# A change to a kernel

A Trainium2 kernel in raw Bass. Each change is traced through the code before it is run; then its result is given, and at the end why.

## The inputs

From the reference program:

~~~python
D_MODEL = 1024
BATCH = 1
SEQ = 512
DEPTH = 1
HEAD_DIM = 64
DIFF_HEADS = 4
DIFF_VDIM = 2 * HEAD_DIM
DIFF_WIDTH = DIFF_HEADS * DIFF_VDIM
DIL_HEADS = 4
DIL_WIDTH = DIL_HEADS * HEAD_DIM
DIL_WINDOWS = (128, 512, 2048)
DIL_DILATIONS = (1, 4, 16)
DIL_NKEYS = DIL_WINDOWS[0] // DIL_DILATIONS[0] + 1
MEM_HEADS = 4
MEM_WIDTH = MEM_HEADS * HEAD_DIM
N_MEM = 256
D_MIX = DIFF_WIDTH + DIL_WIDTH + MEM_WIDTH
C_DIFF_Q = 0
C_DIFF_K = C_DIFF_Q + DIFF_WIDTH
C_DIFF_V = C_DIFF_K + DIFF_WIDTH
C_DIL_Q = C_DIFF_V + DIFF_WIDTH
C_DIL_K = C_DIL_Q + DIL_WIDTH
C_DIL_V = C_DIL_K + DIL_WIDTH
C_MEM_Q = C_DIL_V + DIL_WIDTH
D_IN = C_MEM_Q + MEM_WIDTH
Q_BLOCK = 128
DIL_Q_BLOCK = 64
N_EXPERTS = 32
TOP_K = 4
D_FF = D_MODEL
SWIGLU_ALPHA = 1.702
SWIGLU_LIMIT = 7.0
MOE_BLOCK = 256
NORM_EPS = 1e-5
kernel_name = "hymba_diff_dilated_mem_moe_block"
_drawn_inputs = setup_inputs
def setup_inputs(seed: int = 0) -> dict:
    key = jax.random.key(seed)
    ks = jax.random.split(key, 18)
    f32 = jnp.float32
    def nrm(k, shape, scale):
        return jax.random.normal(k, shape, f32) * scale
    return {
        "x": nrm(ks[0], (BATCH, SEQ, D_MODEL), 1.0),
        "mem": nrm(ks[1], (BATCH, N_MEM, D_MODEL), 1.0),
        "attn_norm_g": 1.0 + nrm(ks[2], (DEPTH, D_MODEL), 0.02),
        "mem_norm_g": 1.0 + nrm(ks[3], (DEPTH, D_MODEL), 0.02),
        "w_in": nrm(ks[4], (DEPTH, D_MODEL, D_IN), D_MODEL ** -0.5),
        "diff_lambda_qk": nrm(ks[5], (DEPTH, 4, HEAD_DIM), 0.1),
        "diff_subln_g": 1.0 + nrm(ks[6], (DEPTH, DIFF_VDIM), 0.02),
        "w_mem_kv": nrm(ks[7], (DEPTH, D_MODEL, 2 * MEM_WIDTH), D_MODEL ** -0.5),
        "w_out": nrm(ks[8], (DEPTH, D_MIX, D_MODEL), D_MIX ** -0.5),
        "ffn_norm_g": 1.0 + nrm(ks[9], (DEPTH, D_MODEL), 0.02),
        "w_router": nrm(ks[10], (DEPTH, D_MODEL, N_EXPERTS), D_MODEL ** -0.5),
        "b_router": nrm(ks[11], (DEPTH, N_EXPERTS), 0.01),
        "w_gate_up": nrm(ks[12], (DEPTH, N_EXPERTS, D_MODEL, 2 * D_FF), D_MODEL ** -0.5),
        "b_gate_up": nrm(ks[13], (DEPTH, N_EXPERTS, 2 * D_FF), 0.01),
        "w_down": nrm(ks[14], (DEPTH, N_EXPERTS, D_FF, D_MODEL), D_FF ** -0.5),
        "b_down": nrm(ks[15], (DEPTH, N_EXPERTS, D_MODEL), 0.01),
        "final_norm_g": 1.0 + nrm(ks[16], (D_MODEL,), 0.02),
    }
def setup_inputs(seed=0):
    import zlib
    import numpy as np
    out = dict(_drawn_inputs(seed))
    spreads = {}
    factors = {'mem_norm_g': 6.366,
     'b_gate_up': 23.871,
     'b_down': 27.567,
     'final_norm_g': 8.171,
     'diff_lambda_qk': 3.029,
     'diff_subln_g': 6.07,
     'ffn_norm_g': 3.053,
     'b_router': 4.22}
    for name, (base, spread) in spreads.items():
        noise = np.random.default_rng([zlib.crc32(name.encode()), seed]).standard_normal(out[name].shape)
        drawn = base * np.exp(spread * noise) if base else spread * noise
        out[name] = __import__('jax').numpy.asarray(drawn.astype(out[name].dtype))
    for name, factor in factors.items():
        out[name] = (out[name] * factor).astype(out[name].dtype)
    return out
~~~

## The kernel

This version passes the check below. Parts that the changes do not touch are left out, as marked.

~~~python
import math
from contextlib import ExitStack
import numpy as np
import concourse.bass as bass
from concourse import mybir
F32 = mybir.dt.float32
F32R = mybir.dt.float32r
I32 = mybir.dt.int32
U32 = mybir.dt.uint32
ALU = mybir.AluOpType
ACT = mybir.ActivationFunctionType
AX_X = mybir.AxisListType.X
P = 128
D = 1024
KT = D // P
S = 512
NT = S // P
MEM = 256
DH = 64
HEADS = 4
DIL = ((128, 1), (512, 4), (2048, 16))
E = 32
# ... lines 23 to 25 left out
ALPHA = 1.702
# ... lines 27 to 29 left out
SCALE = DH ** -0.5
NEG = -1e30
UC = 512
HALF = KT // 2 * UC
# ... lines 34 to 36 left out
ROWS = S + P
# ... lines 38 to 53 left out
def constants():
# ... lines 55 to 60 left out
    for t in range(NT):
        c[:, C_TOK + t] = t * P + p + 1
    c[:, C_IDLE] = S + p + 1
# ... lines 64 to 79 stand in the diff
    x_rows = x.rearrange("b (t p) d -> p (b t) d", p=P)
    mem_rows = mem.rearrange("b (t p) d -> p (b t) d", p=P)
    out_rows = out.rearrange("b (t p) d -> p (b t) d", p=P)
    h_dram = nc.dram_tensor("normed_rows", (S, D), F32).ap()
    sum_dram = nc.dram_tensor("sum_rows", (ROWS, D), F32).ap()
    def weight_columns(w, c):
# ... lines 86 to 91 stand in the diff
        def sb(name, shape, dt):
            return ctx.enter_context(nc.sbuf_tensor(name, shape, dt))
        def sem(name):
            return ctx.enter_context(nc.semaphore(name))
        raw = sb("raw", [P, 6, HALF], F32)
        w_hi = sb("w_hi", [P, 4, HALF], F32R)
        w_lo = sb("w_lo", [P, 4, HALF], F32R)
        R = sb("turned", [P, 2 * KT * S], F32R)
        F = sb("arena", [P, 15360], F32)
        cst = sb("cst", [P, N_CONST], F32)
        gains = sb("gains", [P, 3 * KT + 1], F32)
        stat = sb("stat", [P, 8, 8], F32)
        nrm = sb("nrm", [P, 4, 16], F32)
# ... lines 105 to 111 stand in the diff
        iota = cst[:, C_IOTA:C_IOTA + P]
        g_attn, g_mem, g_ffn = (gains[:, i * KT:(i + 1) * KT] for i in range(3))
        g_mix = gains[:, 3 * KT:3 * KT + 1]
# ... lines 115 to 120 stand in the diff
        gain_rows = F[0:3 * KT + 1, 14592:14592 + P]
        qk = F[:, 0:7168].rearrange("p (i s) -> p i s", i=14)
        dil_v = F[:, 7168:8192].rearrange("p (t n) -> p t n", t=NT)
        mem_v = F[:, 8192:8704].rearrange("p (t n) -> p t n", t=2)
        mem_k = F[:, 8704:9216].rearrange("p (t n) -> p t n", t=2)
# ... lines 126 to 133 stand in the diff
        w_rt = F[:, 10240:10496].rearrange("p (k e) -> p k e", k=KT)
        at = [10496]
        def small(n):
# ... lines 137 to 176 left out
        g_final = F[:, 9728:10752]
        hx, lx = (R[:, i * D:(i + 1) * D].rearrange("p (k s) -> p k s", k=KT) for i in (0, 1))
        ha, la = (R[:, i * D:(i + 1) * D].rearrange("p (k s) -> p k s", k=KT) for i in (2, 3))
        bias = R[:, 4 * D:7 * D]
        pick = R[:, 7 * D:7 * D + P]
        pick_y = R[:, 7 * D + P:7 * D + 2 * P]
        gains_turned, gains_ready = sem("gains_turned"), sem("gains_ready")
        const_in, gains_in, mem_in, x_in, pos_in, lam_in_s = (
            sem(n) for n in ("const_in", "gains_in", "mem_in", "x_in", "pos_in", "lam_in_s"))
        raw_in = [sem(f"raw_in{i}") for i in range(6)]
        hi_ready, lo_ready, half_used = sem("hi_ready"), sem("lo_ready"), sem("half_used")
        dve_seq = sem("dve_seq")
        squares = sem("squares")
        normed = sem("normed")
        turn_in, turn_hi, turn_lo = sem("turn_in"), sem("turn_hi"), sem("turn_lo")
        proj_in, proj_out = sem("proj_in"), sem("proj_out")
# ... lines 193 to 201 stand in the diff
        top_ready, gates_e = sem("top_ready"), sem("gates_e")
        gather_go, scatter_go = sem("gather_go"), sem("scatter_go")
        chosen_ready, rank_in, hot_ready, tab_in, tab_ready = (
            sem(n) for n in ("chosen_ready", "rank_in", "hot_ready", "tab_in", "tab_ready"))
        bias_in_s, bias_ready = sem("bias_in_s"), sem("bias_ready")
        idx_ready, h_in, y_sent, x1_sent = (sem(n) for n in ("idx_ready", "h_in", "y_sent", "x1_sent"))
        xtp_done, xhi_ready, xlo_ready = sem("xtp_done"), sem("xhi_ready"), sem("xlo_ready")
        atp_done, ahi_ready, alo_ready = sem("atp_done"), sem("ahi_ready"), sem("alo_ready")
        pick_ready, pick_y_ready, ybias_done = sem("pick_ready"), sem("pick_y_ready"), sem("ybias_done")
        gu_done, up_ready, prod_ready, sig_ready, act_ready = (
            sem(n) for n in ("gu_done", "up_ready", "prod_ready", "sig_ready", "act_ready"))
        y_free = sem("y_free")
        gf_in, fin_in, fin_out = sem("gf_in"), [sem(f"fin_in{t}") for t in range(NT)], sem("fin_out")
        out_sent = sem("out_sent")
        tasks = attention_tasks()
        real = {t: i for i, t in enumerate(t for t in tasks if t and t[0] != "mix")}
        turned = {t: i for i, t in enumerate(t for t in tasks if t)}
        by_turn = list(turned)
# ... lines 220 to 233 stand in the diff
        for u in (1, 2, 3, 4):
            TILES += [(u, 512, False, 0, t * P) if u == 3 else (u, S, True, t * P, 0) for t in range(NT)]
# ... lines 236 to 255 stand in the diff
            else:
                eng.wait_ge(proj_in, sum(not t[5] for t in TILES[:n + 1]))
        GU, DN = KT, KT // 2
# ... lines 259 to 262 left out
        def _(sp):
            sp.dma_start(mr, mem_rows).then_inc(mem_in, 16)
            sp.dma_start(cst[:, :], const).then_inc(const_in, 16)
            for i, g in enumerate((attn_norm_g, mem_norm_g, ffn_norm_g)):
# ... lines 267 to 273 stand in the diff
            first_phase(1)
            sp.dma_start(xr, x_rows).then_inc(x_in, 16)
            for half in range(2, 2 * PHASE_A_UNITS):
                if half >= 4:
                    sp.wait_ge(lo_ready, half - 3)
# ... lines 279 to 286 stand in the diff
                sp.dma_start(raw[:, i % 6, :].rearrange("p (e n) -> p e n", e=1),
                             gu_dram[bass.ds(e, 1), :, k, :]
                             .rearrange("e p n -> p e n")).then_inc(raw_in[i % 6], 16)
            def down(e, j, i, free):
                sp.wait_ge(lo_ready, free)
# ... lines 292 to 294 left out
            for k in range(4):
                gate_up(0, k, k, 13 + k)
            sp.wait_ge(mix_lo, 2 * NT)
# ... lines 298 to 305 stand in the diff
            gate_up(0, 6, 6, 17)
            gate_up(0, 7, 7, 18)
            sp.wait_ge(tab_ready, 1)
            loops = sp.value_load(loops_i[0:1, :], min_val=E - 1, max_val=MAX_LOOPS)
            with sp.Fori(1, loops + 1) as b:
                before, e = (sp.value_load(exp_i[0:1, bass.ds(b + i, 1)], min_val=0, max_val=E - 1)
# ... lines 312 to 314 left out
                for j in range(DN):
                    down(before, j, 2 * GU + j, b * 12 + (7 + GU + j))
            e = sp.value_load(exp_i[0:1, bass.ds(loops, 1)], min_val=0, max_val=E - 1)
            for j in range(DN):
# ... lines 319 to 328 stand in the diff
        def _(pool):
            pool.dma_start(lam_in, diff_lambda_qk.to_broadcast([P, 4, DH])).then_inc(lam_in_s, 16)
            pool.wait_ge(exp_done, NR)
            pool.dma_start(w_rt, w_router[0].rearrange("(k p) e -> p k e", p=P)).then_inc(router_in, 16)
# ... lines 333 to 339 stand in the diff
                pool.dma_start(F[i * E:(i + 1) * E, 2 * FF:3 * FF], b_down[0]).then_inc(bias_in_s, 16)
            pool.wait_ge(tab_ready, 1)
            pool.wait_ge(rows_out, 16 * NT)
            pool.dma_start(g_final, final_norm_g.unsqueeze(0).to_broadcast([P, D])).then_inc(gf_in, 16)
# ... lines 344 to 354 left out
            def scatter(b, n_idx):
                copied, rows, sent = pool.snap(n_idx), pool.snap(b + 2), pool.snap(b * 16 + 16)
# ... lines 357 to 371 left out
        def _(a):
# ... lines 373 to 383 left out
            def mean_square(src, col):
                a.activation(junk, src, ACT.Square, scale=1.0 / math.sqrt(D),
                             accum_out=nrm[:, 0, col:col + 1]).then_inc(squares, 1)
# ... lines 387 to 394 left out
            for k in range(KT):
                a.wait_ge(turn_in, k + 1)
                a.activation(act_hi[:, k, 0:MEM], psum[k][:, 0:MEM], ACT.Copy,
                             scale=g_mem[:, k:k + 1]).then_inc(turn_hi, 1)
# ... lines 399 to 407 left out
            def proj_evac(n, dst, width):
                wait_tile(a, n)
                a.activation(dst, psum[proj_bank(n)][:, 0:width], ACT.Copy).then_inc(proj_out, 1)
# ... lines 411 to 414 left out
            for k in range(KT):
                a.wait_ge(turn_in, KT + k + 1)
                a.activation(act_hi[:, k, :], psum[k][:, :], ACT.Copy,
                             scale=g_attn[:, k:k + 1]).then_inc(turn_hi, 1)
            n = 4
            dsts = [(qk[:, i, :], S) for i in range(8)] + [(diff_v[:, t, :], 512) for t in range(NT)]
            dsts += [(qk[:, 8 + i, :], S) for i in range(4)]
            dsts += [(dil_v[:, t, :], 256) for t in range(NT)] + [(qk[:, 12 + i, :], S) for i in range(2)]
            for n in range(4, N_DENSE):
                if n % 4 == 0:
                    hi_a(n // 2 + 2)
# ... lines 426 to 433 stand in the diff
                if t is not None:
# ... lines 435 to 441 stand in the diff
                    else:
# ... lines 443 to 450 stand in the diff
                    st = stat[:, r % 8, :]
                    n = n_keys(t)
                    a.wait_ge(max_done, r + 1)
# ... lines 454 to 471 stand in the diff
                    a.wait_ge(ht_in, i + 1)
                    if t >= 2:
                        a.wait_ge(lg_in, t - 1)
                    a.activation(hT[:, t % 2, 4 * q:4 * q + 4, :],
                                 psum[i % 4][:, :].rearrange("p (k s) -> p k s", k=4), ACT.Copy).then_inc(ht_out, 1)
                hi_m(t)
            a.wait_ge(top_ready, 1)
            for t in range(NT):
                a.activation(gate_e[:, t, :], top[:, t, 0:TOPK], ACT.Exp, bias=ntop[:, t:t + 1],
                             accum_out=gate_s[:, t:t + 1]).then_inc(gates_e, 1)
            def turn_x(q, n):
                a.wait_ge(xtp_done, n)
                a.activation(hx[:, 4 * q:4 * q + 4, :],
                             psum[6 + q][:, :].rearrange("p (k s) -> p k s", k=4), ACT.Copy).then_inc(xhi_ready, 1)
# ... lines 486 to 489 left out
            def sigmoid(n):
                a.wait_ge(prod_ready, n)
                a.activation(sig_t, gu_psum[:, :].rearrange("p (i two) -> p two i", two=2)[:, 0, :], ACT.Sigmoid,
                             scale=ALPHA).then_inc(sig_ready, 1)
            def y_out(used, column, sent):
                a.wait_ge(half_used, used)
                a.wait_ge(y_sent, sent)
                for c in range(2):
                    ins = a.activation(y_row[:, c * 512:(c + 1) * 512], psum[4 + c][:, :], ACT.Copy,
                                       scale=gate_t[:, column])
# ... lines 500 to 527 left out
            turn_act(0, b + 1)
            turn_act(1, b + 1)
            y_out(b * 12 + (16 + GU + DN), bass.ds(b, 1), b * 16 + 16)
# ... lines 531 to 537 stand in the diff
            def link(ins):
# ... lines 539 to 546 stand in the diff
                for _ in range(3):
                    link(v.scalar_tensor_tensor(out=t1, in0=y, scalar=-0.5, in1=y, op0=ALU.mult, op1=ALU.mult))
                    link(v.tensor_tensor(t2, t1, ms, ALU.mult))
                    link(v.scalar_tensor_tensor(out=y, in0=t2, scalar=1.5, in1=y, op0=ALU.add, op1=ALU.mult))
            def lo(half, slot, raw_ap):
                v.wait_ge(hi_ready, half + 1)
                v.tensor_tensor(w_lo[:, slot, :], raw_ap, w_hi[:, slot, :].bitcast(F32),
                                ALU.subtract).then_inc(lo_ready, 1)
            def lo_a(half):
                lo(half, half % 4, raw[:, half % 4, :])
            def lo_m(i, b=None):
                half = 16 + i
# ... lines 559 to 588 left out
            for k in range(KT):
                v.wait_ge(turn_hi, KT + k + 1)
# ... lines 591 to 596 left out
            def soft(t):
                r = real[t]
                st = stat[:, r % 8, :]
# ... lines 600 to 625 stand in the diff
                p1, p2 = probs[:, r % 2, 0, 0:n], probs[:, r % 2, 1, 0:n]
                link(v.tensor_scalar(p1, p1, st[:, 6:7], None, ALU.mult))
                v.scalar_tensor_tensor(out=p1, in0=p2, scalar=st[:, 7:8], in1=p1, op0=ALU.mult,
                                       op1=ALU.add).then_inc(prob_ready, 1)
            mixes = [0]
            def finish(t):
                if t[0] == "mix":
# ... lines 633 to 639 stand in the diff
                                           op1=ALU.subtract).then_inc(mix_lo, 1)
# ... lines 641 to 682 stand in the diff
            v.wait_ge(router_in, 32)
            v.wait_ge(g_row_in, 16)
# ... lines 685 to 691 stand in the diff
                link(v.tensor_copy(lg[:, t, :], psum[4 + t][:, 0:E]))
                link(v.max(top[:, t, :], lg[:, t, :]))
                link(v.max_index(top_i[:, t, :], top[:, t, :], lg[:, t, :]))
                if t < NT - 1:
                    lo_m(t)
            v.tensor_scalar(ntop, top[:, :, 0], -1.0, None, ALU.mult).then_inc(top_ready, 1)
# ... lines 698 to 702 left out
            v.tensor_tensor(chosen, chosen, picked[:, :, 3, :], ALU.add).then_inc(chosen_ready, 1)
# ... lines 704 to 833 left out
            turn_act(1, b * 2 + 2)
            v.wait_ge(gf_in, 16)
# ... lines 836 to 842 stand in the diff
            def three(bank, a, b, first=False, last=False):
                pe.matmul(bank, a[0], b[0], start=first, stop=False)
                pe.matmul(bank, a[0], b[1], start=False, stop=False)
                return pe.matmul(bank, a[1], b[0], start=False, stop=last)
            def w_part(slot, c0, c1):
                return w_hi[:, slot, c0:c1], w_lo[:, slot, c0:c1]
            def project(n, part=None):
                u, width, turned_out, c0, s0, is_last = TILES[n]
                bank = psum[proj_bank(n)][:, 0:width]
                for k in range(KT) if part is None else range(part * (KT // 2), (part + 1) * (KT // 2)):
                    half = 2 * u + k // 4
                    at0 = k % 4 * UC + c0
                    if k % 4 == 0:
                        pe.wait_ge(lo_ready, half + 1)
                    if turned_out:
                        ins = three(bank, w_part(half % 4, at0, at0 + P),
                                    (act_hi[:, k, s0:s0 + width], act_lo[:, k, s0:s0 + width]), k == 0, k == KT - 1)
                    else:
                        ins = three(bank, (act_hi[:, k, s0:s0 + P], act_lo[:, k, s0:s0 + P]),
                                    w_part(half % 4, at0, at0 + width), k == 0, k == KT - 1)
                    if is_last and k == 3:
# ... lines 864 to 882 stand in the diff
            pe.wait_ge(gains_ready, 1)
            pe.wait_ge(normed, 2)
            for k in range(KT):
# ... lines 886 to 888 left out
            pe.wait_ge(turn_lo, KT)
# ... lines 890 to 892 left out
            pe.wait_ge(proj_out, 4)
# ... lines 894 to 897 left out
            pe.wait_ge(turn_lo, 2 * KT)
            for n in range(4, N_DENSE):
                if n >= 8:
                    pe.wait_ge(proj_out, n - 3)
                project(n)
            pe.wait_ge(proj_out, N_DENSE)
            for i in range(ALL_STEPS):
                t = task(i)
# ... lines 906 to 968 stand in the diff
            pe.wait_ge(router_in, 32)
            for t in range(NT):
# ... lines 971 to 984 left out
            for t in range(NT):
                bank = psum[0][:, t * E:(t + 1) * E]
# ... lines 987 to 1075 left out
def kernel(**inputs):
# ... lines 1077 to 1083 left out
    for name, a in given.items():
        arrays[f"in_{name}_dram"] = a
        args.append(nc.dram_tensor(f"in_{name}_dram", a.shape, mybir.dt.from_np(a.dtype), kind="ExternalInput").ap())
    args.append(nc.dram_tensor("out_0_dram", (1, S, D), F32, kind="ExternalOutput").ap())
# ... lines 1088 to 1090 left out
~~~

## The check

Each version is built for the chip and then run in the instruction-level simulator with its race detector on. The run must end, and the outputs must be finite and agree with the reference within bounds. A version can fail by a data race, a semaphore race, a deadlock, NaN or inf, wrong values, a read of memory that it has not written, or a refusal by the build. The simulator fills memory that was never written with NaN and refuses most reads of bytes that still belong to an earlier tile.

## Change 1, to the kernel above

~~~diff
--- before.py
+++ after.py
@@ -64,16 +64,13 @@
     c[:, C_ROWMOD] = np.where(p < 2 * E, p % E, -1)
     return c
 def attention_tasks():
-    tasks = [("diff", h, qb) for qb in range(NT) for h in range(HEADS)]
-    late = []
-    for qb in range(NT):
-        heads = [(kind, h, qb) for kind in ("dil", "mem") for h in range(HEADS)]
-        if qb == 0:
-            tasks += heads[:2] + [("mix", 0, t) for t in range(NT)] + heads[2:]
-        else:
-            tasks += heads[:1] + late + heads[1:]
-        late = [("mix", 1, qb)]
-    return tasks + [None] + late
+    diff = [("diff", h, qb) for qb in range(NT) for h in range(HEADS)]
+    short = [[(kind, p, qb) for kind in ("dil", "mem") for p in range(2)] for qb in range(NT)]
+    tasks = diff[:14] + [("mix", 0, 0), ("mix", 0, 1)] + diff[14:] + [("mix", 0, 2)]
+    tasks += short[0][:2] + [("mix", 0, 3)] + short[0][2:]
+    for qb in range(1, NT):
+        tasks += short[qb][:1] + [("mix", 1, qb - 1)] + short[qb][1:]
+    return tasks + [None, ("mix", 1, NT - 1)]
 def hymba_layer(nc, x, mem, attn_norm_g, mem_norm_g, w_in, diff_lambda_qk, diff_subln_g, w_mem_kv,
                 w_out, ffn_norm_g, w_router, b_router, w_gate_up, b_gate_up, w_down, b_down,
                 final_norm_g, const, postab, out):
@@ -86,6 +83,7 @@
         return w.rearrange("(k p) n -> p k n", p=P)[:, :, c * UC:(c + 1) * UC]
     phase_a = [weight_columns(w_mem_kv[0], 0)] + [weight_columns(w_in[0], c) for c in range(5)] \
         + [weight_columns(w_out[0], c) for c in range(2)]
+    out_halves = [(6 + c, k0) for k0 in (0, KT // 2) for c in range(2)]
     gu_dram = w_gate_up[0].rearrange("e (k p) n -> e p k n", p=P)
     dn_dram = w_down[0].rearrange("e (k p) n -> e p k n", p=P)
     with ExitStack() as ctx:
@@ -105,7 +103,11 @@
         lamw = sb("lamw", [P, 8], F32)
         gu_psum = ctx.enter_context(nc.psum_tensor("gu_bank", [P, 4 * 512], F32))
         psum = [gu_psum[:, i * 512:(i + 1) * 512] for i in range(4)]
-        psum += [ctx.enter_context(nc.psum_tensor(f"bank{i}", [P, 512], F32))[:, :] for i in range(4, 8)]
+        turn_psum = ctx.enter_context(nc.psum_tensor("turn_bank", [P, 2 * 512], F32))
+        psum += [turn_psum[:, i * 512:(i + 1) * 512] for i in range(2)]
+        psum += [ctx.enter_context(nc.psum_tensor(f"bank{i}", [P, 512], F32))[:, :] for i in (6, 7)]
+        pair_sc = gu_psum[:, :].rearrange("p (r j s) -> p r j s", r=2, j=2)
+        pair_turn = turn_psum[:, :].rearrange("p (j s) -> p j s", j=2)
         ident = cst[:, C_IDENT:C_IDENT + P]
         tri = cst[:, C_TRI:C_TRI + P]
         ones = cst[:, C_ONES:C_ONES + P]
@@ -115,6 +117,7 @@
         act_hi = R[:, 0:KT * S].rearrange("p (k s) -> p k s", k=KT)
         act_lo = R[:, KT * S:].rearrange("p (k s) -> p k s", k=KT)
         xr = F[:, 0:4096].rearrange("p (t d) -> p t d", t=NT)
+        x1 = [F[:, d0:d0 + D] for d0 in (2 * D, 3 * D, 0, D)]
         mr = F[:, 4096:6144].rearrange("p (t d) -> p t d", t=2)
         junk = F[:, 13312:14336]
         lam_in = F[:, 14336:14592].rearrange("p (a d) -> p a d", a=4)
@@ -126,8 +129,7 @@
         pos = F[:, 9216:13312].rearrange("p (h u) -> p h u", h=8)
         probs = F[:, 13312:15360].rearrange("p (i j s) -> p i j s", i=2, j=2)
         diff_v = raw[:, 4, :].rearrange("p (t n) -> p t n", t=NT)
-        pt = raw[:, 5, 0:1024].rearrange("p (i s) -> p i s", i=2)
-        mix = raw[:, 5, 1024:2048].rearrange("p (i n) -> p i n", i=2)
+        pt = raw[:, 5, :].rearrange("p (i j s) -> p i j s", i=2, j=2)
         xn = F[:, 4096:8192].rearrange("p (t d) -> p t d", t=NT)
         hT = F[:, 8192:10240].rearrange("p (i k s) -> p i k s", i=2, k=KT)
         g_row = F[:, 12288:13312]
@@ -193,9 +195,9 @@
         lam_dots, lam_exp, lam_ready = sem("lam_dots"), sem("lam_exp"), sem("lam_ready")
         sc_ready, max_done, exp_done, prob_ready = (
             sem(n) for n in ("sc_ready", "max_done", "exp_done", "prob_ready"))
-        pt_in, pt_out, mix_lo, pv_done, out_done = (
-            sem(n) for n in ("pt_in", "pt_out", "mix_lo", "pv_done", "out_done"))
-        x_again, wo_done, x1_ready = sem("x_again"), sem("wo_done"), sem("x1_ready")
+        pt_in, pt_out, mix_lo, pv_done, out_done, rows_normed = (
+            sem(n) for n in ("pt_in", "pt_out", "mix_lo", "pv_done", "out_done", "rows_normed"))
+        x_again, wo_in, wo_done = [sem(f"x_again{i}") for i in range(2)], sem("wo_in"), sem("wo_done")
         rows_out = sem("rows_out")
         router_in, g_row_in = sem("router_in"), sem("g_row_in")
         ht_in, ht_out, lg_in, lg_out = sem("ht_in"), sem("ht_out"), sem("lg_in"), sem("lg_out")
@@ -220,14 +222,13 @@
         NR, NTURN = len(real), len(turned)
         LAG_T, LAG_V = 2, 3
         STEPS = len(tasks) + LAG_V
-        def out_bank(r):
-            return 1 if r > HEADS * NT and r % 2 else 6
         def task(i):
             return tasks[i] if 0 <= i < len(tasks) else None
         def is_real(t):
             return t is not None and t[0] != "mix"
         def n_keys(t):
             return MEM if t[0] == "mem" else P * (t[2] + 1)
+        N_DIFF = HEADS * NT
         def turned_index(r):
             return turned[list(real)[r]]
         TILES = [(0, MEM, True, 0, 0), (0, MEM, True, P, 0), (0, MEM, False, MEM, 0), (0, MEM, False, MEM, P)]
@@ -236,20 +237,44 @@
         TILES += [(5, 256, False, 0, t * P) for t in range(NT)] + [(5, S, True, 256 + j * P, 0) for j in range(2)]
         N_IN = len(TILES)
         N_DENSE = 16
-        TILES += [(u, 512, False, 0, t * P) for t in range(NT) for u in (6, 7)]
         TILES = [t + (all(other[0] != t[0] for other in TILES[n + 1:]),) for n, t in enumerate(TILES)]
-        def proj_bank(n):
-            return n % 4 if n < N_DENSE else 0 if n == len(TILES) - 1 else 7
-        FILL, at_step = {}, 0
-        for n in range(N_DENSE, len(TILES)):
-            if n >= N_IN:
-                at_step = max(at_step, tasks.index(("mix", 1, (n - N_IN) // 2)) + LAG_V + 1)
+        OUTS = [(0, 0), (1, 0), (2, 0), (0, 1), (3, 0), (1, 1), (2, 1), (3, 1)]
+        OUTS = [(t, k, c) for t, k in OUTS for c in range(2)]
+        OUT_STEPS = (18, 19, 20, 21, 26, 27, 29, 30, 32, 33, 34, 35, 39, 40, 44, 45)
+        X1_DONE = [OUTS.index((t, 1, 1)) + 1 for t in range(NT)]
+        FILL = {}
+        for n in range(N_DENSE, N_IN):
             for part in ((None,) if TILES[n][1] == 256 else (0, 1)):
-                FILL[at_step] = (n, part)
-                at_step += 1
-        DONE = {i + 1: n for i, (n, part) in FILL.items() if part != 0}
+                FILL[len(FILL)] = ("in", n, part)
+        FIRST_OUT = len(FILL)
+        for j, i in enumerate(OUT_STEPS):
+            FILL[i] = ("out", j, None)
+        DONE = {i + 1: f[:2] for i, f in FILL.items() if f[2] != 0}
         SPLIT = {1: 10, 3: 11, 9: 12, 11: 13, 17: 14, 19: 15}
         ALL_STEPS = max(STEPS, max(DONE) + 1)
+        BANK, BEFORE, last = {}, {}, {}
+        for i in range(ALL_STEPS):
+            uses = []
+            if i in FILL and FILL[i][2] != 1:
+                kind, n, part = FILL[i]
+                uses.append(((kind, n), (7 - 2 * (n % 2)) if kind == "in" else 6 + i % 2))
+            if is_real(task(i - LAG_V)):
+                uses.append((("pv", real[task(i - LAG_V)]), 6 if i < FIRST_OUT else 7 - i % 2))
+            for use, bank in uses:
+                BANK[use], BEFORE[use] = bank, last.get(bank)
+                last[bank] = use
+        def wait_bank(eng, use):
+            if BEFORE[use] is not None:
+                kind, n = BEFORE[use]
+                eng.wait_ge({"in": proj_out, "out": wo_done, "pv": out_done}[kind], n + 1)
+        def proj_bank(n):
+            return n % 4 if n < N_DENSE else BANK["in", n]
+        def wait_out(eng, j):
+            t, k, c = OUTS[j]
+            if t == NT - 1:
+                eng.wait_ge(half_used, 12 + 2 * k + c + 1)
+            else:
+                eng.wait_ge(wo_in, sum(o[0] < NT - 1 for o in OUTS[:j + 1]))
         def wait_tile(eng, n):
             if TILES[n][5]:
                 eng.wait_ge(half_used, 2 * TILES[n][0] + 2)
@@ -267,7 +292,7 @@
                 sp.dma_start(gain_rows[i * KT:(i + 1) * KT, :], g.rearrange("o (k p) -> (o k) p", p=P)).then_inc(gains_in, 16)
             sp.dma_start(gain_rows[3 * KT:, :], diff_subln_g).then_inc(gains_in, 16)
             def first_phase(half):
-                u, k0 = half // 2, half % 2 * (KT // 2)
+                u, k0 = (half // 2, half % 2 * (KT // 2)) if half < 12 else out_halves[half - 12]
                 sp.dma_start(raw[:, half % 4, :].rearrange("p (k n) -> p k n", k=KT // 2),
                              phase_a[u][:, k0:k0 + KT // 2, :]).then_inc(raw_in[half % 4], 16)
             first_phase(0)
@@ -279,8 +304,10 @@
                 first_phase(half)
                 if half == 3:
                     sp.dma_start(pos, postab.rearrange("h p u -> p h u")).then_inc(pos_in, 16)
+            sp.wait_ge(sc_ready, N_DIFF)
+            sp.dma_start(F[:, 2 * D:4 * D].rearrange("p (t d) -> p t d", t=2), x_rows[:, 0:2, :]).then_inc(x_again[0], 16)
             sp.wait_ge(pt_in, turned[("mix", 0, NT - 1)] + 1)
-            sp.dma_start(xr, x_rows).then_inc(x_again, 16)
+            sp.dma_start(F[:, 0:2 * D].rearrange("p (t d) -> p t d", t=2), x_rows[:, 2:4, :]).then_inc(x_again[1], 16)
             def gate_up(e, k, i, free=None):
                 if free is not None:
                     sp.wait_ge(lo_ready, free)
@@ -298,8 +325,9 @@
             sp.wait_ge(pv_done, NR)
             gate_up(0, 4, 4)
             gate_up(0, 5, 5)
-            sp.wait_ge(wo_done, 2 * NT)
-            sp.dma_start(sum_dram[0:S, :].rearrange("(t p) d -> p t d", p=P), xr).then_inc(x1_sent, 16)
+            for t in range(NT):
+                sp.wait_ge(wo_done, X1_DONE[t])
+                sp.dma_start(sum_dram[t * P:(t + 1) * P, :], x1[t]).then_inc(x1_sent, 16)
             for t in range(NT):
                 sp.wait_ge(normed, 6 + t + 1)
                 sp.dma_start(h_dram[t * P:(t + 1) * P, :], xn[:, t, :]).then_inc(rows_out, 16)
@@ -319,10 +347,10 @@
                 down(e, j, GU + j, loops * 12 + (19 + j))
             sp.wait_ge(y_sent, loops * 16 + 32)
             for t in range(NT):
-                sp.dma_start(xr[:, t, :], sum_dram[t * P:(t + 1) * P, :]).then_inc(fin_in[t], 16)
+                sp.dma_start(x1[t], sum_dram[t * P:(t + 1) * P, :]).then_inc(fin_in[t], 16)
             for t in range(NT):
                 sp.wait_ge(fin_out, t + 1)
-                sp.dma_start(out_rows[:, t, :], xr[:, t, :]).then_inc(out_sent, 16)
+                sp.dma_start(out_rows[:, t, :], x1[t]).then_inc(out_sent, 16)
             sp.wait_ge(rows_out, 16 * NT)
             sp.wait_ge(out_sent, 16 * NT)
         @block.gpsimd
@@ -333,7 +361,7 @@
             pool.dma_start(br_row, b_router).then_inc(router_in, 16)
             pool.dma_start(g_row, ffn_norm_g.to_broadcast([P, D])).then_inc(g_row_in, 16)
             pool.wait_ge(normed, 6 + NT)
-            pool.wait_ge(x1_sent, 16)
+            pool.wait_ge(x1_sent, 16 * NT)
             pool.dma_start(sum_dram[S:ROWS, :], xn[:, 0, :]).then_inc(y_sent, 16)
             for i in range(2):
                 pool.dma_start(F[i * E:(i + 1) * E, 0:2 * FF], b_gate_up[0]).then_inc(bias_in_s, 16)
@@ -426,8 +454,8 @@
                     hi_a(n // 2 + 3)
                 proj_evac(n, *dsts[n - 4])
             for i in range(STEPS):
-                if DONE.get(i, N_IN) < N_IN:
-                    proj_evac(DONE[i], *dsts[DONE[i] - 4])
+                if i in DONE and DONE[i][0] == "in":
+                    proj_evac(DONE[i][1], *dsts[DONE[i][1] - 4])
                 if i in SPLIT:
                     hi_a(SPLIT[i])
                 t = task(i - LAG_T)
@@ -435,7 +463,7 @@
                     ti = turned[t]
                     a.wait_ge(pt_in, ti + 1)
                     if t[0] == "mix":
-                        src = psum[4 + ti % 2][:, :].rearrange("p (k s) -> p k s", k=4)
+                        src = psum[4].rearrange("p (k s) -> p k s", k=4)
                         dst = act_hi[:, 4 * t[1]:4 * t[1] + 4, t[2] * P:(t[2] + 1) * P]
                         a.activation(dst, src, ACT.Copy,
                                      scale=g_mix if t[1] == 0 else 1.0).then_inc(pt_out, 1)
@@ -443,8 +471,8 @@
                         r = real[t]
                         if r >= 2:
                             a.wait_ge(pv_done, r - 1)
-                        n = n_keys(t)
-                        a.activation(pt[:, r % 2, 0:n], psum[4 + ti % 2][:, 0:n], ACT.Copy).then_inc(pt_out, 1)
+                        n, heads = n_keys(t), 1 if t[0] == "diff" else 2
+                        a.activation(pt[:, r % 2, 0:heads, 0:n], pair_turn[:, 0:heads, 0:n], ACT.Copy).then_inc(pt_out, 1)
                 t = task(i)
                 if is_real(t):
                     r = real[t]
@@ -454,18 +482,19 @@
                     if t[0] == "mem":
                         if r >= 2:
                             a.wait_ge(pt_in, turned_index(r - 2) + 1)
-                        a.activation(probs[:, r % 2, 0, 0:n], psum[2 * (r % 2)][:, 0:n], ACT.Exp,
-                                     bias=st[:, 2:3], scale=SCALE, accum_out=st[:, 4:5]).then_inc(exp_done, 1)
+                        for j in range(2):
+                            ins = a.activation(probs[:, r % 2, j, 0:n], pair_sc[:, r % 2, j, 0:n], ACT.Exp,
+                                               bias=st[:, 2 + j:3 + j], scale=SCALE, accum_out=st[:, 4 + j:5 + j])
+                        ins.then_inc(exp_done, 1)
                     else:
-                        branches = 2 if t[0] == "diff" else 1
-                        for j in range(branches):
+                        for j in range(2):
                             ins = a.activation(probs[:, r % 2, j, 0:n], probs[:, r % 2, j, 0:n], ACT.Exp,
                                                bias=st[:, 2 + j:3 + j], accum_out=st[:, 4 + j:5 + j])
                         ins.then_inc(exp_done, 1)
             for t in range(NT):
-                a.wait_ge(wo_done, 2 * t + 2)
+                a.wait_ge(wo_done, X1_DONE[t])
                 a.wait_ge(squares, 6 + t)
-                mean_square(xr[:, t, :], t)
+                mean_square(x1[t], t)
             for t in range(NT):
                 for q in range(2):
                     i = 2 * t + q
@@ -531,7 +560,7 @@
             for t in range(NT):
                 a.wait_ge(fin_in[t], 16)
                 a.wait_ge(squares, 10 + t)
-                mean_square(xr[:, t, :], t)
+                mean_square(x1[t], t)
         @block.vector
         def _(v):
             seq = [0]
@@ -539,8 +568,8 @@
                 seq[0] += 1
                 ins.then_inc(dve_seq, 1)
                 v.wait_ge(dve_seq, seq[0])
-            def rsqrt(n):
-                ms, y, t1, t2 = (nrm[:, i, 0:n] for i in range(4))
+            def rsqrt(n, c0=0):
+                ms, y, t1, t2 = (nrm[:, i, c0:c0 + n] for i in range(4))
                 link(v.tensor_scalar(ms, ms, EPS, None, ALU.add))
                 link(v.tensor_scalar(t1.bitcast(I32), ms.bitcast(I32), 1, None, ALU.arith_shift_right))
                 link(v.tensor_scalar(y.bitcast(I32), t1.bitcast(I32), -1, 0x5F3759DF, ALU.mult, ALU.add))
@@ -600,26 +629,24 @@
                 n = n_keys(t)
                 v.wait_ge(sc_ready, r + 1)
                 if t[0] == "mem":
-                    link(v.tensor_reduce(st[:, 0:1], psum[2 * (r % 2)][:, 0:n], AX_X, ALU.max))
-                    v.tensor_scalar(st[:, 2:3], st[:, 0:1], -SCALE, None, ALU.mult).then_inc(max_done, 1)
+                    link(v.tensor_reduce(st[:, 0:2], pair_sc[:, r % 2, :, 0:n], AX_X, ALU.max))
+                    v.tensor_scalar(st[:, 2:4], st[:, 0:2], -SCALE, None, ALU.mult).then_inc(max_done, 1)
                     return
                 if r >= 2:
                     v.wait_ge(pt_in, turned_index(r - 2) + 1)
-                branches = 2 if t[0] == "diff" else 1
-                table = t[1] if t[0] == "diff" else HEADS + t[1]
-                for j in range(branches):
-                    link(v.tensor_tensor_reduce(probs[:, r % 2, j, 0:n], psum[2 * (r % 2) + j][:, 0:n],
+                for j in range(2):
+                    table = t[1] if t[0] == "diff" else HEADS + 2 * t[1] + j
+                    link(v.tensor_tensor_reduce(probs[:, r % 2, j, 0:n], pair_sc[:, r % 2, j, 0:n],
                                                 pos[:, table, S - n:S], SCALE, NEG, ALU.add, ALU.max,
                                                 st[:, j:j + 1]))
-                v.tensor_scalar(st[:, 2:2 + branches], st[:, 0:branches], -1.0, None,
-                                ALU.mult).then_inc(max_done, 1)
+                v.tensor_scalar(st[:, 2:4], st[:, 0:2], -1.0, None, ALU.mult).then_inc(max_done, 1)
             def combine(t):
                 r = real[t]
                 st = stat[:, r % 8, :]
                 n = n_keys(t)
                 v.wait_ge(exp_done, r + 1)
                 if t[0] != "diff":
-                    v.reciprocal(st[:, 6:7], st[:, 4:5]).then_inc(prob_ready, 1)
+                    v.reciprocal(st[:, 6:8], st[:, 4:6]).then_inc(prob_ready, 1)
                     return
                 link(v.reciprocal(st[:, 6:8], st[:, 4:6]))
                 link(v.tensor_scalar(st[:, 7:8], st[:, 7:8], lamw[:, 5:6], None, ALU.mult))
@@ -633,7 +660,7 @@
                     ti = turned[t]
                     mixes[0] += 1
                     v.wait_ge(pt_out, ti + 1)
-                    src = psum[4 + ti % 2][:, :].rearrange("p (k s) -> p k s", k=4)
+                    src = psum[4].rearrange("p (k s) -> p k s", k=4)
                     part = (slice(None), slice(4 * t[1], 4 * t[1] + 4), slice(t[2] * P, (t[2] + 1) * P))
                     v.scalar_tensor_tensor(out=act_lo[part], in0=src, scalar=g_mix if t[1] == 0 else 1.0,
                                            in1=act_hi[part].bitcast(F32), op0=ALU.mult,
@@ -641,42 +668,43 @@
                     return
                 kind, h, qb = t
                 r = real[t]
-                o = psum[out_bank(r)]
+                o = psum[BANK["pv", r]]
                 v.wait_ge(pv_done, r + 1)
                 if kind != "diff":
-                    if qb >= 2 and (kind, h) == ("dil", 0):
-                        v.wait_ge(pt_in, turned[("mix", 1, qb - 2)] + 1)
-                    at0 = 256 * (kind == "mem") + h * DH
-                    v.tensor_scalar(mix[:, qb % 2, at0:at0 + DH], o[:, 0:DH], stat[:, r % 8, 6:7], None,
+                    rows = qk[:, (8 if kind == "dil" else 12) + h, qb * P:(qb + 1) * P]
+                    v.tensor_tensor(rows.rearrange("p (j d) -> p j d", j=2), o[:, 0:P].rearrange("p (j d) -> p j d", j=2),
+                                    stat[:, r % 8, 6:8].unsqueeze(2).to_broadcast([P, 2, DH]),
                                     ALU.mult).then_inc(out_done, 1)
                     return
                 mine = qk[:, h, qb * P:(qb + 1) * P]
+                col = qb * HEADS + h
                 link(v.tensor_copy(mine, o[:, 0:P]))
-                ins = v.tensor_tensor_reduce(o[:, P:2 * P], mine, mine, 1.0 / P, 0.0, ALU.mult, ALU.add,
-                                             nrm[:, 0, h * NT + qb:h * NT + qb + 1])
-                if (h, qb) != (HEADS - 1, NT - 1):
-                    ins.then_inc(out_done, 1)
+                v.tensor_tensor_reduce(o[:, P:2 * P], mine, mine, 1.0 / P, 0.0, ALU.mult, ALU.add,
+                                       nrm[:, 0, col:col + 1]).then_inc(out_done, 1)
+                if h != HEADS - 1:
                     return
-                link(ins)
-                rsqrt(HEADS * NT)
-                rows = qk[:, 0:HEADS, :].rearrange("p h (q d) -> p (h q) d", q=NT)
-                v.tensor_tensor(rows, rows, nrm[:, 1, :].unsqueeze(2).to_broadcast([P, HEADS * NT, P]),
-                                ALU.mult).then_inc(out_done, 1)
-            def add_residual(n):
-                if n == N_IN:
-                    v.wait_ge(x_again, 16)
-                wait_tile(v, n)
-                c, t = (n - N_IN) % 2, (n - N_IN) // 2
-                half_row = xr[:, t, c * 512:(c + 1) * 512]
-                v.tensor_tensor(half_row, psum[proj_bank(n)][:, :], half_row, ALU.add).then_inc(wo_done, 1)
+                v.wait_ge(out_done, r + 1)
+                rsqrt(HEADS, qb * HEADS)
+                rows = qk[:, 0:HEADS, qb * P:(qb + 1) * P]
+                v.tensor_tensor(rows, rows, nrm[:, 1, qb * HEADS:(qb + 1) * HEADS].unsqueeze(2)
+                                .to_broadcast([P, HEADS, P]), ALU.mult).then_inc(rows_normed, 1)
+            def add_residual(j):
+                t, k, c = OUTS[j]
+                if (k, c) == (0, 0) and t % 2 == 0:
+                    v.wait_ge(x_again[t // 2], 16)
+                wait_out(v, j)
+                half_row = x1[t][:, c * 512:(c + 1) * 512]
+                v.tensor_tensor(half_row, psum[BANK["out", j]], half_row, ALU.add).then_inc(wo_done, 1)
             for i in range(ALL_STEPS):
-                if DONE.get(i, 0) >= N_IN:
-                    add_residual(DONE[i])
+                if task(i - LAG_V) is not None and not is_real(task(i - LAG_V)):
+                    finish(task(i - LAG_V))
+                if i in DONE and DONE[i][0] == "out":
+                    add_residual(DONE[i][1])
                 if is_real(task(i)):
                     soft(task(i))
                 if is_real(task(i - 1)):
                     combine(task(i - 1))
-                if task(i - LAG_V) is not None:
+                if is_real(task(i - LAG_V)):
                     finish(task(i - LAG_V))
                 if i in SPLIT:
                     lo_a(SPLIT[i])
@@ -685,7 +713,7 @@
             v.wait_ge(squares, 6 + NT)
             rsqrt(NT)
             for t in range(NT):
-                v.scalar_tensor_tensor(out=xn[:, t, :], in0=xr[:, t, :], scalar=nrm[:, 1, t:t + 1], in1=g_row,
+                v.scalar_tensor_tensor(out=xn[:, t, :], in0=x1[t], scalar=nrm[:, 1, t:t + 1], in1=g_row,
                                        op0=ALU.mult, op1=ALU.mult).then_inc(normed, 1)
             for t in range(NT):
                 v.wait_ge(lg_in, t + 1)
@@ -836,7 +864,7 @@
             v.wait_ge(squares, 10 + NT)
             rsqrt(NT)
             for t in range(NT):
-                v.scalar_tensor_tensor(out=xr[:, t, :], in0=xr[:, t, :], scalar=nrm[:, 1, t:t + 1], in1=g_final,
+                v.scalar_tensor_tensor(out=x1[t], in0=x1[t], scalar=nrm[:, 1, t:t + 1], in1=g_final,
                                        op0=ALU.mult, op1=ALU.mult).then_inc(fin_out, 1)
         @block.tensor
         def _(pe):
@@ -864,19 +892,23 @@
                         ins.then_inc(half_used, 1)
                 if part != 0:
                     ins.then_inc(half_used if is_last else proj_in, 1)
-            def fill(n, part):
+            def project_out(j):
+                t, k, c = OUTS[j]
+                half = 12 + 2 * k + c
+                pe.wait_ge(mix_lo, NT * k + t + 1)
+                pe.wait_ge(lo_ready, half + 1)
+                for kk in range(4):
+                    rows = (slice(None), 4 * k + kk, slice(t * P, (t + 1) * P))
+                    ins = three(psum[BANK["out", j]], (act_hi[rows], act_lo[rows]),
+                                w_part(half % 4, kk * UC, (kk + 1) * UC), kk == 0, kk == 3)
+                ins.then_inc(half_used if t == NT - 1 else wo_in, 1)
+            def fill(kind, n, part):
                 if part != 1:
-                    if n < N_IN:
-                        pe.wait_ge(proj_out, n)
-                    else:
-                        pe.wait_ge(mix_lo, NT + (n - N_IN) // 2 + 1)
-                        if proj_bank(n) == 0:
-                            pe.wait_ge(exp_done, NR)
-                        elif n == N_IN:
-                            pe.wait_ge(proj_out, n)
-                        else:
-                            pe.wait_ge(wo_done, n - N_IN)
-                project(n, part)
+                    wait_bank(pe, (kind, n))
+                if kind == "in":
+                    project(n, part)
+                else:
+                    project_out(n)
             pe.wait_ge(const_in, 16)
             pe.wait_ge(gains_in, 64)
             pe.transpose(psum[0][:, 0:3 * KT + 1], gain_rows, ident[0:3 * KT + 1, 0:3 * KT + 1]).then_inc(gains_turned, 1)
@@ -906,63 +938,61 @@
                 if is_real(t):
                     kind, h, qb = t
                     r = real[t]
-                    if r == HEADS * NT:
+                    if r == N_DIFF:
                         pe.wait_ge(proj_out, N_IN)
                     n = n_keys(t)
                     if r >= 2:
                         pe.wait_ge(exp_done, r - 1)
                     q0 = qb * P
-                    if kind == "diff":
-                        for j in range(2):
-                            rows = slice(j * DH, (j + 1) * DH)
-                            ins = pe.matmul(psum[2 * (r % 2) + j][:, 0:n], qk[rows, h, q0:q0 + P],
-                                            qk[rows, 4 + h, 0:n], start=True, stop=True)
-                    else:
-                        rows = slice(h % 2 * DH, (h % 2 + 1) * DH)
-                        q_tile, keys = (8, qk[rows, 10 + h // 2, 0:n]) if kind == "dil" \
-                            else (12, mem_k[rows, h // 2, :])
-                        ins = pe.matmul(psum[2 * (r % 2)][:, 0:n], qk[rows, q_tile + h // 2, q0:q0 + P], keys,
+                    q, keys = {"diff": (qk[:, h, :], qk[:, 4 + h % HEADS, :]),
+                               "dil": (qk[:, 8 + h % 2, :], qk[:, 10 + h % 2, :]),
+                               "mem": (qk[:, 12 + h % 2, :], mem_k[:, h % 2, :])}[kind]
+                    for j in range(2):
+                        rows = slice(j * DH, (j + 1) * DH)
+                        ins = pe.matmul(pair_sc[:, r % 2, j, 0:n], q[rows, q0:q0 + P], keys[rows, 0:n],
                                         start=True, stop=True)
                     ins.then_inc(sc_ready, 1)
-                if i in FILL:
-                    fill(*FILL[i])
                 t = task(i - LAG_T)
                 if t is not None:
                     ti = turned[t]
-                    if ti >= 2:
-                        before = by_turn[ti - 2]
+                    if ti >= 1:
+                        pe.wait_ge(pt_out, ti)
+                        before = by_turn[ti - 1]
                         if before[0] == "mix":
                             pe.wait_ge(mix_lo, NT * before[1] + before[2] + 1)
+                    if t[0] == "mix":
+                        if t[1]:
+                            pe.wait_ge(out_done, real[("mem", 1, t[2])] + 1)
                         else:
-                            pe.wait_ge(pt_out, ti - 1)
-                    if t[0] == "mix":
-                        last_head = ("diff", HEADS - 1, NT - 1) if t[1] == 0 else ("mem", HEADS - 1, t[2])
-                        pe.wait_ge(out_done, real[last_head] + 1)
-                        for k in range(4):
-                            rows = mix[:, t[2] % 2, k * P:(k + 1) * P] if t[1] else qk[:, k, t[2] * P:(t[2] + 1) * P]
-                            ins = pe.transpose(psum[4 + ti % 2][:, k * P:(k + 1) * P], rows, ident)
+                            pe.wait_ge(rows_normed, t[2] + 1)
+                        for k, i_qk in enumerate((8, 9, 12, 13) if t[1] else range(HEADS)):
+                            ins = pe.transpose(psum[4][:, k * P:(k + 1) * P], qk[:, i_qk, t[2] * P:(t[2] + 1) * P],
+                                               ident)
                     else:
                         r = real[t]
                         pe.wait_ge(prob_ready, r + 1)
-                        for kb in range(n_keys(t) // P):
-                            ins = pe.transpose(psum[4 + ti % 2][:, kb * P:(kb + 1) * P],
-                                               probs[:, r % 2, 0, kb * P:(kb + 1) * P], ident)
+                        for j in range(1 if t[0] == "diff" else 2):
+                            for kb in range(n_keys(t) // P):
+                                ins = pe.transpose(pair_turn[:, j, kb * P:(kb + 1) * P],
+                                                   probs[:, r % 2, j, kb * P:(kb + 1) * P], ident)
                     ins.then_inc(pt_in, 1)
+                if i in FILL:
+                    fill(*FILL[i])
                 t = task(i - LAG_V)
                 if is_real(t):
                     kind, h, qb = t
                     r = real[t]
                     pe.wait_ge(pt_out, turned[t] + 1)
-                    if r >= 1:
-                        pe.wait_ge(out_done, r if r <= HEADS * NT else r - 1)
+                    wait_bank(pe, ("pv", r))
                     nb = n_keys(t) // P
-                    for kb in range(nb):
-                        values = {"diff": diff_v[:, kb, h * P:(h + 1) * P],
-                                  "dil": dil_v[:, kb, h * DH:(h + 1) * DH],
-                                  "mem": mem_v[:, kb % 2, h * DH:(h + 1) * DH]}[kind]
-                        ins = pe.matmul(psum[out_bank(r)][:, 0:P if kind == "diff" else DH],
-                                        pt[:, r % 2, kb * P:(kb + 1) * P], values,
-                                        start=kb == 0, stop=kb == nb - 1)
+                    for j in range(1 if kind == "diff" else 2):
+                        width = P if kind == "diff" else DH
+                        v0 = h * P if kind == "diff" else (2 * h + j) * DH
+                        values = {"diff": diff_v, "dil": dil_v, "mem": mem_v}[kind]
+                        for kb in range(nb):
+                            ins = pe.matmul(psum[BANK["pv", r]][:, j * DH:j * DH + width],
+                                            pt[:, r % 2, j, kb * P:(kb + 1) * P], values[:, kb, v0:v0 + width],
+                                            start=kb == 0, stop=kb == nb - 1)
                     ins.then_inc(pv_done, 1)
             pe.wait_ge(exp_done, NR)
             pe.wait_ge(out_done, NR)
~~~

### Trace

1. Hunks in order.
- `attention_tasks`: heads paired, mixes moved.
- `out_halves`: w_out halves reordered for raw slots 0-3.
- PSUM: `turn_psum` becomes banks 4-5; `pair_sc` covers banks 0-3.
- `x1`: F columns 2048, 3072, 0, 1024 for t=0..3.
- `pt` takes all of raw slot 5; `mix` goes.
- Semaphores `rows_normed`, `wo_in`, a pair of `x_again`.
- `OUTS`, `FILL`, `BANK`, `BEFORE`, `wait_bank`, `wait_out`.
- SP: x reloads, per-row sum stores, x1 in the tail. Pool: `x1_sent` to 64.
- ACT: paired evacuation and exp. DVE: `rsqrt` offset, soft, combine, finish, residual, mixes first in a step.
- PE: `project_out`, paired scores, turns, PV; fill moved behind the turn.

2. Task list. Positions 0-13 are diff, 14-15 mix(0,0) and (0,1), 16-17 diff, 18 mix(0,2), 19-20 dil, 21 mix(0,3), 22-23 mem. Then mix(1,0) is 25, mix(1,1) 30, mix(1,2) 35, None 39, mix(1,3) 40. STEPS is 44, NR 32. Tiles number 26, so input fills take 8+4+4 = 16 steps, 0 to 15. Output steps start at 18, so no key collides; the last is 45, making ALL_STEPS 47. DVE and PE run all 47; ACT's 44 cover the last turn at 42.

3. Are `act_hi` rows overwritten while projections still read them? mix(0,0) turns at PE step 16, behind the last input fill at 15. The tensor-engine page of the Trainium skill states that MATMULs start and complete in program order, so `pt_in` from that turn follows the projection reads. ACT waits `pt_in`, DVE waits `pt_out`.

4. Input banks: n even takes 7, odd takes 5. n=16 and 17 have no predecessor; `pe.wait_ge(proj_out, N_DENSE)` stands before the loop. n=18 at step 4 waits `proj_out` 17, issued by ACT at step 2. n=25 at step 14 waits 24, issued at step 12. Bank 5 next carries the second half of a pair turn at step 21, after `pe.wait_ge(proj_out, N_IN)` at r=16, step 19.

5. Shared banks 6 and 7. PV 12 at step 15 uses 6; PV 13 at 16 uses 7 after `proj_out` 25. Out j0 at 18 uses 6 after `out_done` 13. PV 14 at 19 uses 6 after `wo_done` 1, which DVE gives at the start of step 19. Out j2 at 20 waits `out_done` 15, from the end of DVE step 19. Middle: out j6 at 29 follows j5 on bank 7; PV of task 27 at 30 waits `wo_done` 7. Last: j14 at 44 follows PV 31 (step 41) on bank 6, j15 at 45 follows PV 30 (step 40) on 7. PE issues fill before PV, exactly as `uses` records them.

6. Can the loop deadlock around mixes? PE's turn at step i waits `pt_out` of task i-3 (ACT step i-1) and, if that was a mix, `mix_lo`. DVE finishes this mix at the beginning of step i, before `soft(task(i))`, whose `pt_in` wait may need that same PE turn. The moved call thus breaks the possible cycle. The turn also precedes fill, so the waits of the same step's fill cannot hold it. Inside DVE step i-1 the waits need only PE and ACT steps up to i-1, besides SP's x reloads for residuals j0 and j4.

7. Mix sources: mix(0,3) turns at 23, `rows_normed` 4 comes at DVE step 20. mix(1,3) turns at 42 after `out_done` 32, DVE step 41. Output waits on `mix_lo`: j0 needs 1 (DVE 17), j6 at 29 needs 5 (DVE 28), j14 at 44 needs 8 (DVE 43). Increments follow task order, so counts name the right mixes.

8. Weight halves. 12 and 13 hold k 0-3 for c=0,1; 14 and 15 hold k 4-7. `half = 12 + 2*k + c` agrees. The last row t=3 releases them in order at j8, j9, j14, j15, raising `half_used` from 12 to 13, 14, 15, 16, matching `wait_out`. Loads of half 15 need `lo_ready` 12, from DVE step 3. The waits inside `hi_a` are in left-out lines.

9. Do x reloads destroy live qk? Columns 2048-4095 are qk 4-7, diff keys read only by diff scores; `sp.wait_ge(sc_ready, N_DIFF)` covers all sixteen. Columns 0-2047 are qk 0-3; the SP wait for mix(0,3)'s `pt_in` follows their final read. Residual j0 waits `x_again[0]`, j4 `x_again[1]`; t=1 and t=3 come later on DVE. The 16 scores finish at step 17 and the mix turn at 23, ahead of those users.

10. Same-engine read after write: j0 writes x1[0] and j6 reads it on DVE with no `link`. PE waits `wo_done` 1 before PV 14, and DVE waits `pv_done` 15, so a semaphore path exists. j8 to j14: out j10 on bank 6 waits `wo_done` 9, and DVE later takes PE's `wo_in` or `half_used`. j9 is covered by PV of task 31 waiting 10. The earlier rows have similar bank reuse. Closed.

11. `rsqrt(HEADS, qb*HEADS)`: the reduction now increments `out_done`, and `v.wait_ge(out_done, r + 1)` replaces the link. Four columns col = 4qb..4qb+3 are all written. The final scaling uses `nrm[:, 1]` behind a linked op. ACT reuses columns 0-3 only after `wo_done` 8.

12. Paired heads. Pair p lies in qk 8+p, keys 10+p, mem 12+p, rows split at 64. Tables are HEADS+2p+j, values start at (2p+j)*64. The output [128, 2, 64] replaces the pair's own q block after its scores; turn order 8, 9, 12, 13 gives mix chunks dil then mem. `st[:, 6:8]` written in combine reaches finish through `prob_ready`, PE and `pv_done`. The multiply has one PSUM input and one SBUF broadcast, legal by the PSUM page's one-PSUM-input rule.

13. Does the second head's start flag harm the first? It clears bits across the bank, but the skill's PSUM page says only bits, never data, are cleared, and the first group has ended with stop. Score heads have a bank each.

14. Buffers: `pt` halves wait `pv_done` r-1; probs wait `pt_in` of r-2, whose increment follows both heads' transposes. Raw 5 is reloaded after `pv_done` NR. `pair_turn` is rewritten only after `pt_out` ti. PE score banks wait `exp_done` r-1, behind both heads' reads.

15. Tail. Row completions are 8, 12, 14, 16; ACT and SP wait them. Four stores raise `x1_sent` to 64, and Pool waits 64 plus `normed` before bias overwrites columns 0-3071. xn over qk 8-13 waits all squares, hence all 16 residuals and earlier turns. Final loads, squares and stores all name x1[t], so the permutation is consistent.

16. No fault emerges from the printed lines. The riskiest access is the x reload over qk 4-7, closed by `sp.wait_ge(sc_ready, N_DIFF)`; the riskiest order is the mix-before-soft chain, closed by the moved `finish`. The forecast is a pass, with residual doubt about left-out waits.

Verdict before the run: it passes the check (chance of passing: 86 in 100).

### Result

The version passed the check. It also gave the right result on a Trainium2 chip.

## Why change 1 passed

A near version deadlocked:

~~~text
DeadlockException: Deadlock detected!
simulate(): machine quiescent with 14 timeline(s) still parked — deadlock:
  Core 0: PE waits for DVE, DVE waits for PE.
  The program has branches, so an instruction said to be still to come may never run.
  Core 0: PE is stuck at I-3229 (EventSemaphore, just before kernel.py:974): mix_lo (Sem134) is 3 and must be >= 4. DVE I-1662 (TensorScalarPtr, kernel.py:665) would add 1, but comes 6 instructions after I-1654, where DVE is stuck; 4 more instructions would add to it.
  Core 0: DVE is stuck at I-1654 (CustomDveAnt, kernel.py:639): pt_in (Sem132) is 
~~~

From that version to this one:

~~~diff
--- before.py
+++ after.py
@@ -697,4 +697,6 @@
                 v.tensor_tensor(half_row, psum[BANK["out", j]], half_row, ALU.add).then_inc(wo_done, 1)
             for i in range(ALL_STEPS):
+                if task(i - LAG_V) is not None and not is_real(task(i - LAG_V)):
+                    finish(task(i - LAG_V))
                 if i in DONE and DONE[i][0] == "out":
                     add_residual(DONE[i][1])
@@ -703,5 +705,5 @@
                 if is_real(task(i - 1)):
                     combine(task(i - 1))
-                if task(i - LAG_V) is not None:
+                if is_real(task(i - LAG_V)):
                     finish(task(i - LAG_V))
                 if i in SPLIT:
~~~

The easiest place to break is the chain from a mix to the next soft. PE's transpose for a task waits, when the task before it was a mix, on `pe.wait_ge(mix_lo, NT * before[1] + before[2] + 1)`. DVE raises `mix_lo` in `finish`. At step 24, PE turns task 22 behind mix(0,3), task 21, so it needs `mix_lo` 4. DVE's `soft(task(24))` is a dil score; its `turned_index(r - 2)` names task 22, so it waits for the `pt_in` of that very turn.

This version finishes mixes first: `if task(i - LAG_V) is not None and not is_real(task(i - LAG_V))` stands ahead of `soft`, so `mix_lo` reaches 4 and PE proceeds. The near version called `finish` for everything after `soft` and `combine`. Its message shows that ring: PE holds at `mix_lo` 3, needing 4; DVE holds at `pt_in`, with the adding instruction 6 later in its own queue. The message is cut before the `pt_in` values; step 24 follows from the printed task list.

Earlier mixes escape: at step 17 `soft` needs the turn of task 13, made at step 15, and at steps 18 and 21 the task is itself a mix. The deciding rule, a cycle of in-order queues, comes from the code and the message.

The trace in hindsight. The forecast was right. Step 6 decided it: it named the moved mix `finish`, its place before `soft`, and the shared PE turn, but gave the cycle generally without running step 24, where it closes. The recount agrees: `STEPS` 44, `ALL_STEPS` 47, row completions 8, 12, 14, 16, and the bank predecessors of steps 4 and 5. Step 8 left the waits inside `hi_a` open, since those lines are not printed; step 10 extended "similar bank reuse" to rows it did not list; step 15 used a width `FF` whose definition is not printed. The pass shows none of these failed in this run, and the chip gave the right result.

To carry over. When a software-pipelined loop's stages move, for each wait one engine makes inside a step, check that the increment it needs is not queued later in the same step behind a wait for something that the first engine issues only after its own wait. Run the particular steps where a special task, here a mix, precedes the task whose turn is needed.
